# A change to a kernel

A Trainium2 kernel in raw Bass. Each change is traced through the code before it is run; then its result is given, and at the end why.

## The inputs

From the reference program:

~~~python
D_MODEL = 1024
BATCH = 1
SEQ = 256
DEPTH = 1
DEC_BATCH = 8
DEC_SEQ = 4
PAST_LEN = 256
PAGE_SIZE = 128
HEAD_DIM = 64
GROUP_WIDTH = D_MODEL // 2
GROUP_HEADS = GROUP_WIDTH // HEAD_DIM
N_KV_HEADS = 2 * GROUP_HEADS
MOBA_BLOCK = 256
MOBA_TOP_K = 3
Q_BLOCK = 128
ROPE_THETA = 10000.0
N_MEM = 256
MEM_HEADS = 4
MEM_HEAD_DIM = D_MODEL // MEM_HEADS
MEM_WIDTH = MEM_HEADS * MEM_HEAD_DIM
N_EXPERTS = 32
TOP_K = 4
D_FF = D_MODEL
SWIGLU_LIMIT = 7.0
SWIGLU_ALPHA = 1.702
EXPERT_BLOCK = 128
DEEPNORM_ALPHA = (2 * DEPTH) ** 0.25
DEEPNORM_BETA = (8 * DEPTH) ** -0.25
LN_EPS = 1e-5
RMS_EPS = 1e-6
ATT_SCALE = HEAD_DIM ** -0.5
F32 = jnp.float32
kernel_name = 'moba_stickbreak_hybrid_decode_step'
_drawn_inputs = setup_inputs
def setup_inputs(seed: int = 0) -> dict:
    key = jax.random.key(seed)
    ks = jax.random.split(key, 32)
    def nrm(i, shape, scale):
        return jax.random.normal(ks[i], shape, F32) * scale
    n_pages = PAST_LEN // PAGE_SIZE
    n_used = DEC_BATCH * n_pages
    n_phys = n_used + max(1, n_used // 4)
    page_table = jax.random.permutation(ks[0], n_phys)[:n_used].reshape(DEC_BATCH, n_pages).astype(jnp.int32)
    L, D, GW, E, F = DEPTH, D_MODEL, GROUP_WIDTH, N_EXPERTS, D_FF
    return {
        'x_prompt': nrm(1, (BATCH, SEQ, D), 1.0),
        'x_sample': nrm(2, (DEC_BATCH, DEC_SEQ, D), 1.0),
        'mem_prompt': nrm(3, (BATCH, N_MEM, D), 1.0),
        'cache_k': nrm(4, (L, n_phys, PAGE_SIZE, N_KV_HEADS, HEAD_DIM), 1.0),
        'cache_v': nrm(5, (L, n_phys, PAGE_SIZE, N_KV_HEADS, HEAD_DIM), 1.0),
        'cache_mem_k': nrm(6, (L, DEC_BATCH, N_MEM, MEM_HEADS, MEM_HEAD_DIM), 1.0),
        'cache_mem_v': nrm(7, (L, DEC_BATCH, N_MEM, MEM_HEADS, MEM_HEAD_DIM), 1.0),
        'page_table': page_table,
        'w_in': nrm(8, (L, D, 6 * GW), D ** -0.5),
        'g_moba': 1.0 + nrm(9, (L, GW), 0.02),
        'g_sb': 1.0 + nrm(10, (L, GW), 0.02),
        'w_out': nrm(11, (L, 2 * GW, D), (2 * GW) ** -0.5 * DEEPNORM_BETA),
        'ln1_g': 1.0 + nrm(12, (L, D), 0.02),
        'ln1_b': nrm(13, (L, D), 0.02),
        'w_mq': nrm(14, (L, D, MEM_WIDTH), D ** -0.5),
        'w_mkv': nrm(15, (L, D, 2 * MEM_WIDTH), D ** -0.5),
        'w_mo': nrm(16, (L, MEM_WIDTH, D), MEM_WIDTH ** -0.5 * DEEPNORM_BETA),
        'ln2_g': 1.0 + nrm(17, (L, D), 0.02),
        'ln2_b': nrm(18, (L, D), 0.02),
        'w_router': nrm(19, (L, D, E), D ** -0.5),
        'b_router': nrm(20, (L, E), 0.01),
        'w_gu': nrm(21, (L, E, D, 2 * F), D ** -0.5),
        'b_gu': nrm(22, (L, E, 2 * F), 0.02),
        'w_down': nrm(23, (L, E, F, D), F ** -0.5 * DEEPNORM_BETA),
        'b_down': nrm(24, (L, E, D), 0.02),
        'ln3_g': 1.0 + nrm(25, (L, D), 0.02),
        'ln3_b': nrm(26, (L, D), 0.02),
    }
def setup_inputs(seed=0):
    import zlib
    import numpy as np
    out = dict(_drawn_inputs(seed))
    spreads = {}
    factors = {'g_moba': 8.354,
     'g_sb': 3.744,
     'b_gu': 8.0,
     'b_down': 6.235,
     'ln3_g': 7.882,
     'ln3_b': 7.864,
     'b_router': 3.424}
    for name, (base, spread) in spreads.items():
        noise = np.random.default_rng([zlib.crc32(name.encode()), seed]).standard_normal(out[name].shape)
        drawn = base * np.exp(spread * noise) if base else spread * noise
        out[name] = __import__('jax').numpy.asarray(drawn.astype(out[name].dtype))
    for name, factor in factors.items():
        out[name] = (out[name] * factor).astype(out[name].dtype)
    return out
~~~

## The kernel

This version passes the check below. Parts that the changes do not touch are left out, as marked.

~~~python
from contextlib import ExitStack
import concourse.bass as bass
from concourse import mybir
F32 = mybir.dt.float32
BF16 = mybir.dt.bfloat16
I32 = mybir.dt.int32
U32 = mybir.dt.uint32
ALU = mybir.AluOpType
ACT = mybir.ActivationFunctionType
AX = mybir.AxisListType.X
P = 128
D = 1024
KB = D // P
# ... lines 14 to 16 left out
T = NPT + NS
# ... lines 18 to 21 left out
HD = 64
# ... lines 23 to 27 left out
ALPHA = 2.0 ** 0.25
LN_EPS, RMS_EPS = 1e-5, 1e-6
NE = 32
TOPK = 4
CAP = 32
REPS = P // CAP
MORE = 8
MAX_BLOCKS = 4 * T // CAP + NE
LIMIT, SW_ALPHA = 7.0, 1.702
# ... lines 37 to 39 left out
FIRST = 2
GROUP = 5
SLOT = 2048
LATE = 4
KEEP = 12240
EARLY = 6
WIDE = 9
# ... lines 47 to 53 stand in the diff
SUMS = (("tri", 128), ("one", 128), ("one1024", 128))
_at = 0
for _name, _n in RESIDENT + TABLES + SUMS:
    CONST[_name] = (_at, _n)
    _at += _n
TABLES_AT, SUMS_AT = CONST["cos"][0], CONST["tri"][0]
CONST_W = _at
def const_table():
    import numpy as np
    c = np.zeros((P, CONST_W), np.float32)
    def put(name, a):
        at, n = CONST[name]
        c[: a.shape[0], at:at + n] = a
# ... lines 67 to 94 left out
    put("eye4", np.tile(np.eye(32), (4, 1)))
    put("steps", CAP * np.arange(MORE + 2)[None, :].repeat(P, 0))
    rest = NE - FIRST
    odd = list(range(1, rest, 2))
# ... lines 99 to 105 stand in the diff
    items += [("w", "k", i) for i in range(4)] + [("w", "q", i) for i in range(4)] + [("w", "v", i) for i in range(3)]
    items += [("mem",), ("w", "v", 3)] + [item for i in range(3) for item in (("w", "mv", i), ("ck", i))]
# ... lines 108 to 117 left out
def build(nc, A, O):
    ctx = ExitStack()
    with ctx:
        def sb(name, shape, dt=F32):
            return ctx.enter_context(nc.sbuf_tensor(name, shape, dt))
        def sem(name):
            return ctx.enter_context(nc.semaphore(name))
        ring = sb("ring", [P, ALL * SLOT])
        keep = sb("keep", [P, KEEP])
        bank = [ctx.enter_context(nc.psum_tensor(f"bank{i}", [P, 512], F32)) for i in range(8)]
        RESIDENT_AT = 11008
        TABLES_IN, SUMS_IN = EARLY * SLOT, LAST_SLOT * SLOT + 1600
        def C(name, a=0, b=None, rows=P):
            at, n = CONST[name]
            home, at = ((keep, RESIDENT_AT + at) if at < TABLES_AT else (ring, TABLES_IN + at - TABLES_AT) if at < SUMS_AT
                        else (ring, SUMS_IN + at - SUMS_AT))
            return home[0:rows, at + a:at + (n if b is None else b)]
        def carve(base, at, *shape):
            n = 1
            for s in shape:
                n *= s
            v = base[:, at:at + n]
            if len(shape) == 2:
                v = v.rearrange("p (a b) -> p a b", a=shape[0])
            elif len(shape) == 3:
                v = v.rearrange("p (a b c) -> p a b c", a=shape[0], b=shape[1])
            return v
# ... lines 145 to 186 left out
        L0 = LAST_SLOT * SLOT
# ... lines 188 to 200 left out
        nxf = ring[:, L0 + 504:L0 + 536]
        REST = NE - FIRST
        expert_id, key_base = ring[0:NE, L0 + 536:L0 + 537], ring[0:NE, L0 + 540:L0 + 540 + REST]
        key = ring[0:NE, L0 + 572:L0 + 572 + REST]
        own_s, cmp_s = ring[0:NE, L0 + 604:L0 + 604 + REST], ring[0:NE, L0 + 636:L0 + 636 + REST]
# ... lines 206 to 219 stand in the diff
        rankm = carve(keep, 7584, 3, NE)
        gate_s = carve(keep, 7680, 256)
# ... lines 222 to 232 stand in the diff
        lgs = keep[:, 8448:8448 + T]
        bgu = keep[0:96, 9984:9984 + 1024].bitcast(BF16)
        R0 = RESIDENT_AT + TABLES_AT
        gpick = carve(keep, R0, 3, P)
        w_router = carve(keep, R0, KB, NE)
        small = keep[:, R0 + 384:R0 + 416]
        eps_small = keep[:, R0 + 416:R0 + 419]
        vec = keep[:, R0 + 420:R0 + 460]
# ... lines 241 to 249 stand in the diff
        tables_in = sem("tables_in")
        vec_in = sem("vec_in")
# ... lines 252 to 256 left out
        chunk_used = sem("chunk_used")
# ... lines 258 to 261 left out
        pool_step = sem("pool_step")
        zeroed = sem("zeroed")
        eps_ready = sem("eps_ready")
        var_ready = sem("var_ready")
        rstd_ready = sem("rstd_ready")
# ... lines 267 to 272 stand in the diff
        out_read = [sem(f"out_read{i}") for i in range(2)]
        s_stick = sem("s_stick")
        centered = sem("centered")
        rms_done = sem("rms_done")
        moe_dve = sem("moe_dve")
# ... lines 278 to 298 left out
        late_in = sem("late_in")
# ... lines 300 to 304 left out
        first_picked = sem("first_picked")
        seated = sem("seated")
        order_full = sem("order_full")
        order_read = sem("order_read")
        bias_used = sem("bias_used")
# ... lines 310 to 316 stand in the diff
        picked = sem("picked")
        token_full = sem("token_full")
        gather_read = sem("gather_read")
        gather_turned = sem("gather_turned")
# ... lines 321 to 326 stand in the diff
        act_turned = sem("act_turned")
        actT_ready = sem("actT_ready")
        sel_turned = sem("sel_turned")
        selT_ready = sem("selT_ready")
        down_done = sem("down_done")
        y_ready = sem("y_ready")
        comb = sem("comb")
        added = sem("added")
# ... lines 335 to 367 left out
        def place_sample_out(eng, copy, quad, g):
# ... lines 369 to 371 left out
            for hh in range(2):
                rows = slice(HD * hh, HD * hh + HD)
# ... lines 374 to 393 left out
        COMB_BANK = (4, 5, 6, 7)
        LAST_BANK = (COMB_BANK, (0, 1, 3, 2))
        def quarter(ap, j):
            return ap.rearrange("p (g n) -> p g n", g=2)[:, :, 256 * j:256 * j + 256]
        def eps_col(eps, rows=P):
# ... lines 399 to 440 left out
        def _(pe):
# ... lines 442 to 450 left out
            def turn_blocks(name, pieces):
                ps, full = open_fill(name)
                at = 0
                for src in pieces:
                    rows, cols = src.shape[0], src.shape[1]
# ... lines 456 to 508 left out
            def score(p):
# ... lines 510 to 514 left out
                for q0, n_keys, at in ((0, P, 0), (P, 256, P)):
                    for hh in range(2):
                        rows = slice(HD * hh, HD * hh + HD)
# ... lines 518 to 679 left out
            def part_sum(ps, src, m, n):
                rows = slice(32 * (m % 4), 32 * (m % 4) + 32)
# ... lines 682 to 695 left out
            def norm_parts(n, kind):
# ... lines 697 to 699 left out
                for m0 in (0, 4):
# ... lines 701 to 705 left out
                    if n == 1:
                        for m in range(m0, m0 + 4):
                            rows = slice(32 * (m % 4), 32 * (m % 4) + 32)
# ... lines 709 to 886 left out
            pe.sem_inc(x2_used, 1)
            pe.sem_inc(picked, 1)
            pe.sem_inc(bias_used, 1)
            pe.wait_ge(moe_ready, 1)
# ... lines 891 to 899 stand in the diff
                combine_samples(2)
                for c in range(2):
                    for j in range(REPS):
# ... lines 903 to 908 stand in the diff
                    for j in range(REPS):
                        if LAST_BANK[c][j] == 2:
                            pe.wait_ge(added, n * 5 + 2)
# ... lines 912 to 945 stand in the diff
            def chunk_arrived(turn, at, j):
                i = CHUNKS_E * at + j
                uses = GROUP * CHUNKS_E // ALL
                pe.wait_ge(slot_in[i % ALL], turn * (16 * uses) + 16 * (i // ALL + 1))
                return chunk_slot(i)
            def expert_block(turn, at):
                n = pe.snap(blocks_done)
                pe.wait_ge(bias_ready, n + 1)
                for j in range(REPS):
                    last = pe.matmul(bank[1][CAP * j:CAP * j + CAP, :], ebias[0:96, :], quarter(bgu, j), start=True, stop=False)
                last.then_inc(bias_used, 1)
                pe.wait_ge(xg_ready, n + 1)
                for k in range(KB):
# ... lines 959 to 962 left out
                    if k < KB - 1:
                        last.then_inc(chunk_used, 1)
                last.then_inc(gu_done, 1)
# ... lines 966 to 971 stand in the diff
                pe.wait_ge(act_ready, n + 1)
                for i in range(2):
                    last = pe.transpose(bank[1][:, P * i:P * i + P], act_s[:, P * i:P * i + P], C("ident"))
                last.then_inc(act_turned, 1)
                pe.wait_ge(gates_picked, n + 1)
                turn_sel().then_inc(sel_turned, 1)
                turn_gathered(n + 1)
                pe.wait_ge(added, n * 5 + 2)
                pe.wait_ge(actT_ready, n + 1)
                for i in range(4):
# ... lines 982 to 987 left out
                    if i < 3:
                        last.then_inc(chunk_used, 1)
                last.then_inc(down_done, 1)
                pe.reg_add(blocks_done, blocks_done, 1)
            def expert(turn, at, place):
# ... lines 993 to 1000 stand in the diff
                for q in range(GROUP):
                    expert(turn, FIRST + q, turn * GROUP + FIRST + q)
            n = pe.snap(blocks_done)
            pe.wait_ge(y_ready, n + 1)
            pe.wait_ge(selT_ready, n + 1)
            pe.wait_ge(added, n * 5 + 1)
            combine_last(n)
        @block.sync
        def _(sp):
            sp.dma_start(C("ident"), A["consts"][:, 0:P]).then_inc(const_in, 16)
# ... lines 1011 to 1114 left out
        def _(pool):
            done = [0]
            def step(ins):
                done[0] += 1
                ins.then_inc(pool_step, 1)
            def settle():
                pool.wait_ge(pool_step, done[0])
            rows = [("g_moba", 0, 4), ("g_sb", 4, 4), ("ln1_g", 8, 8), ("ln1_b", 16, 8), ("ln2_g", 24, 8), ("ln2_b", 32, 8)]
# ... lines 1123 to 1184 left out
            pool.tensor_copy(tri16, C("tri")).then_inc(zeroed, 1)
            pool.tensor_copy(one16, C("one")).then_inc(zeroed, 1)
            pool.tensor_copy(tri4.rearrange("p (j n) -> p j n", j=REPS),
                             C("tri", 0, NS, NS).unsqueeze(1).broadcast_to([NS, REPS, NS])).then_inc(zeroed, 1)
# ... lines 1189 to 1191 left out
                step(pool.tensor_copy(ebias_src[32 * i:32 * i + 32, :], C("eye4", 0, 32)[32 * i:32 * i + 32, :]))
                settle()
            pool.sem_inc(moe_ready, 1)
            await_fill(pool, ("sq part", 1))
            for j in range(REPS):
                pool.dma_start(y_s[NE * j:NE * j + NE, :], A["b_down"][0][:, 256 * j:256 * j + 256]).then_inc(late_in, 16)
            pool.wait_ge(mean_ready, 2)
            mean_pair = mean_s.unsqueeze(1).broadcast_to([P, 2, T])
            for h in (2, 3):
                y = yT[:, 2 * h:2 * h + 2, :]
                pool.tensor_tensor(y, y, mean_pair, ALU.subtract).then_inc(centered, 1)
            pool.wait_ge(route_ready, 2)
            blocks_done = pool.alloc_register("pool_blocks")
            pool.reg_mov(blocks_done, 0)
# ... lines 1206 to 1241 stand in the diff
            expert_block(pool.value_load(order[0:1, NE - 1:NE], min_val=0, max_val=NE - 1), 0)
            pool.wait_ge(ln3_in, 16 * (2 + 2 * REPS))
            pool.wait_ge(fin_norm, 1)
            pool.tensor_tensor(acc[:, 0, 0:512], acc[:, 0, 0:512], ln3[:, 0, 0:512], ALU.mult).then_inc(fin_pool, 1)
            pool.wait_ge(fin_pool, 1)
            pool.tensor_tensor(acc[:, 0, 0:512], acc[:, 0, 0:512], ln3[:, 1, 0:512], ALU.add).then_inc(fin_pool, 1)
# ... lines 1248 to 1251 left out
        def _(act):
            done, exps, sticks = [0], [0], [0]
            def step(ins):
                done[0] += 1
                ins.then_inc(act_step, 1)
            def settle():
                act.wait_ge(act_step, done[0])
            def copy(out, in_, scale=1.0):
                return act.activation(out, in_, ACT.Copy, scale=scale)
# ... lines 1261 to 1432 left out
            def layer_norm(n, kind, out, gamma, beta, mid, between):
# ... lines 1434 to 1445 left out
                for m in range(KB):
                    act.wait_ge(norm_mul, 4 * n + m // 2 + 1)
                    act.activation(out[:, m, :], yT[:, m, :], ACT.Identity, bias=vec[:, beta + m:beta + m + 1],
                                   scale=vec[:, gamma + m:gamma + m + 1]).then_inc(norm_done, 1)
# ... lines 1450 to 1504 left out
            def token_tile(n, whole, samples, scale):
# ... lines 1506 to 1508 left out
                if c < 2:
                    return copy(whole[:, c, 512 * h:512 * h + 512], ps[:, :], scale)
                return copy(samples, ps[:, 0:256], scale)
            for n in range(len(TOKEN_TILES)):
# ... lines 1513 to 1526 stand in the diff
                last = token_tile(n, tok, tok2, 1.0)
            last.then_inc(y_ready, 1)
            act.wait_ge(route_ready, 2)
            def expert_block():
# ... lines 1531 to 1546 stand in the diff
                act.wait_ge(fin_var, i)
                act.activation(small[:, 24 + c:25 + c], small[:, 24 + c:25 + c], ACT.Sqrt).then_inc(fin_root, 1)
            final_root(1, 0)
            act.wait_ge(fin_scale, 1)
            for h in range(2):
                x = acc[:, 0, 512 * h:512 * h + 512]
                act.activation(x, x, ACT.Identity, bias=small[:, 28:29], scale=small[:, 24:25]).then_inc(fin_norm, 1)
# ... lines 1554 to 1556 left out
            for j in range(REPS):
                act.dma_start(O["y_sample"][:, 256 * j:256 * j + 256], acc2[NS * j:NS * j + NS, :]).then_inc(y_stored, 16)
        @block.vector
        def _(dve):
            done, fronts, exps, logs = [0], [0], [0], [0]
            def step(ins):
                done[0] += 1
                ins.then_inc(dve_step, 1)
            def settle():
                dve.wait_ge(dve_step, done[0])
# ... lines 1567 to 1637 left out
                    step(dve.tensor_tensor_scan(out[:, a:b][:, ::-1], src, C("zero").broadcast_to([P, b - a]), 0.0, ALU.add, ALU.add))
# ... lines 1639 to 1868 left out
            step(dve.tensor_scalar(key_base, C("iota", FIRST, NE, NE), -1.0, 64.0, ALU.mult, ALU.add))
# ... lines 1870 to 1872 left out
            dve.tensor_tensor(lgs, ps[:, 0:T], rstd, ALU.mult).then_inc(read_sem(("lg part",)), 1)
# ... lines 1874 to 1876 left out
                step(dve.tensor_tensor_scan(sum_row[:, 0:n], row, C("zero", rows=1).broadcast_to([1, n]), 0.0, ALU.add, ALU.add))
# ... lines 1878 to 1885 left out
            dve.tensor_scalar(small[:, 0:3], top[:, :, 0:1].rearrange("p c a -> p (c a)"), -1.0, None, ALU.mult).then_inc(router_go, 1)
# ... lines 1887 to 1891 left out
            step(dve.tensor_tensor(eq, C("iota", 0, NE).unsqueeze(1).broadcast_to([P, 3 * TOPK, NE]),
                                   topf.unsqueeze(2).broadcast_to([P, 3 * TOPK, NE]), ALU.is_equal))
# ... lines 1894 to 1903 left out
            dve.tensor_tensor(over, ps[0:NE, 96:128].unsqueeze(2).broadcast_to([NE, NE, MORE]),
                              C("steps", 1, MORE + 1, NE).unsqueeze(1).broadcast_to([NE, NE, MORE]), ALU.is_gt).then_inc(read_sem(("rank",)), 1)
            await_read(dve, ("rank",))
            settle()
            step(dve.tensor_reduce(nxf[0:NE, :], over, AX, ALU.add))
            settle()
# ... lines 1910 to 1923 stand in the diff
            settle()
            step(dve.tensor_tensor(own_s, C("ident", FIRST, NE, NE), key, ALU.mult))
            step(dve.tensor_reduce(own_count, count_s, AX, ALU.add))
# ... lines 1927 to 1933 left out
            dve.tensor_scalar(seat_s, C("seat", 0, REST, NE), place, None, ALU.is_equal).then_inc(seated, 1)
# ... lines 1935 to 1945 left out
            step(dve.scalar_tensor_tensor(gpick[:, 2, :].rearrange("p (j e) -> p j e", j=REPS),
                                          C("diag4").rearrange("p (j e) -> p j e", j=REPS), 0.0,
                                          gates[:, 2, :].unsqueeze(1).broadcast_to([P, REPS, NE]), ALU.is_ge, ALU.mult))
            settle()
            dve.sem_inc(gates_ready, 1)
            ps = bank[1]
# ... lines 1952 to 1958 stand in the diff
            running_sum(nblk_row, NE)
            settle()
            step(copy(before_at[0:1, :], sum_row))
            settle()
# ... lines 1963 to 1980 stand in the diff
                for i in range(5):
                    dve.wait_ge(comb, n * 5 + i + 1)
                    add_output(i)
            def expert_block():
                n = dve.snap(blocks_done)
                dve.wait_ge(gu_done, n + 1)
                dve.tensor_scalar(gate_s, bank[1][:, 0:256], LIMIT, None, ALU.min).then_inc(sig_in, 1)
                dve.tensor_scalar(up_s, bank[1][:, 256:512], LIMIT, -LIMIT, ALU.min, ALU.max).then_inc(moe_dve, 1)
                dve.wait_ge(moe_dve, n * 2 + 2)
                dve.wait_ge(sig_in, n + 1)
                dve.scalar_tensor_tensor(up_s, up_s, 1.0, gate_s, ALU.add, ALU.mult).then_inc(moe_dve, 1)
# ... lines 1992 to 2000 stand in the diff
                return small[:, 16 + 2 * c:18 + 2 * c]
            def final_add(c):
                for j in range(REPS):
                    dve.wait_ge(comb, n * 5 + 1 + REPS * c + j + 1)
# ... lines 2005 to 2018 left out
            def final_apply(c, i, x, gamma, beta):
# ... lines 2020 to 2023 left out
                dve.scalar_tensor_tensor(x, x, small[:, 24 + c:25 + c], beta, ALU.mult, ALU.add).then_inc(fin_ready, 1)
            dve.wait_ge(added, n * 5 + 1)
            dve.wait_ge(comb, n * 5 + 1)
            dve.tensor_tensor(acc2, acc2, bank[2][:, 256:512], ALU.add).then_inc(added, 1)
            dve.wait_ge(added, n * 5 + 2)
# ... lines 2029 to 2033 left out
            dve.scalar_tensor_tensor(square, mean, mean, square, ALU.mult, ALU.add).then_inc(fin_part, 1)
# ... lines 2035 to 2082 left out
~~~

## The check

Each version is built for the chip and then run in the instruction-level simulator with its race detector on. The run must end, and the outputs must be finite and agree with the reference within bounds. A version can fail by a data race, a semaphore race, a deadlock, NaN or inf, wrong values, a read of memory that it has not written, or a refusal by the build. The simulator fills memory that was never written with NaN and refuses most reads of bytes that still belong to an earlier tile. The race detector takes semaphore waits and drains, with what follows from them, as order. Queue order serves between TensorE's matmuls and transposes, except in the row-tile case below; on another engine it does not order a compute instruction's write after an earlier compute instruction's read, whatever the distance. It also counts as data races, when nothing orders them, two engines on one PSUM bank and 32-partition quadrant, reads included; two matmuls from different row tiles of one tiling mode into one bank and quadrant; and two Pool instructions in which different Q7 cores both read or both write the same 16 partitions, the cores being counted from each operand's start partition. A wait on an engine's compute instruction covers its earlier compute instructions. Most reads of SBUF or PSUM bytes last written under another tensor's name are refused, padding included.

## Change 1, to the kernel above

~~~diff
--- before.py
+++ after.py
@@ -47,7 +47,7 @@
 LAST_SLOT = ALL - 1
 ROT = 4
 CONST = {}
-RESIDENT = (("ident", 128), ("slot4", 128), ("diag4", 128), ("iota", 32), ("eye4", 32), ("steps", MORE + 2), ("zero", 1),
+RESIDENT = (("ident", 128), ("slot4", 128), ("diag4", 128), ("iota", 64), ("eye4", 32), ("steps", MORE + 2), ("zero", 1),
             ("seat", 30))
 TABLES = (("cos", T), ("sin", T), ("causal", 3 * 128), ("strict", 128), ("strict_add", 128), ("new_causal", 64),
           ("new_strict", 64), ("new_strict_add", 64), ("one512", 128))
@@ -99,7 +99,7 @@
     middle = rest // 4 - 1
     places = odd[middle:-1] + odd[:middle] + list(range(rest - 2, -1, -2)) + [odd[-1]]
     put("seat", np.argsort(places)[None, :].repeat(P, 0))
-    put("iota", np.arange(32)[None, :].repeat(P, 0))
+    put("iota", np.arange(64)[None, :].repeat(P, 0))
     return c
 def plan_items():
     items = [("xp",), ("xs",)]
@@ -206,14 +206,19 @@
         seat_s, count_s = ring[0:NE, L0 + 668:L0 + 668 + REST], ring[0:NE, L0 + 700:L0 + 700 + NE]
         own_key, place, own_count = (ring[0:NE, L0 + 732 + i:L0 + 733 + i] for i in range(3))
         nblk_row, sum_row = ring[0:1, L0 + 736:L0 + 768], ring[0:1, L0 + 768:L0 + 800]
-        total_f = ring[0:1, L0 + 800:L0 + 801]
+        total_f = ring[0:1, L0 + 800:L0 + 802]
+        passes_f = ring[0:1, L0 + 804:L0 + 804 + FIRST]
         acc = carve(keep, 0, 2, D)
         acc2 = keep[:, 2048:2304]
         tok = carve(keep, 2304, 2, D)
         tok2 = keep[:, 4352:4608]
         selT = carve(keep, 4608, 3 * P)
-        pick = carve(keep, 4992, 3, CAP)
-        group_mean = keep[:, 5120:5120 + P]
+        pick = carve(keep, 4992, 3, 2 * CAP)
+        group_mean = keep[:, 5184:5184 + P]
+        selT2 = carve(keep, 5312, 3 * P)
+        gate2, sig2, up2, act2 = (carve(keep, 5696 + 256 * i, 256) for i in range(4))
+        y2_s = carve(keep, 6720, 256)
+        xg_both = carve(keep, 6976, 512)
         order = keep[:, 7488:7520].bitcast(I32)
         nblk_at = keep[:, 7520:7552].bitcast(I32)
         before_at = keep[:, 7552:7584].bitcast(I32)
@@ -222,11 +227,11 @@
         sig_s = carve(keep, 7936, 256)
         up_s = carve(keep, 8192, 256)
         act_s = carve(keep, 8448, 256)
-        actT = carve(keep, 8704, 2, P)
-        xg_s = carve(keep, 8960, 256)
-        xgT = carve(keep, 9216, KB, CAP)
-        y_s = carve(keep, 9472, 256)
-        first_pick = carve(keep, 9728, 3, CAP)
+        actT = carve(keep, 8704, 4, P)
+        xg_s = xg_both[:, 0:256]
+        xgT = carve(keep, 9216, 2 * KB, CAP)
+        y_s = carve(keep, 9728, 256)
+        first_pick = carve(keep, 8768, 3, 2 * CAP)
         eq = carve(keep, 7680, 3 * TOPK, NE)
         eqg = carve(keep, 8064, 3 * TOPK, NE)
         over = carve(keep, 8064, NE, MORE)[0:NE]
@@ -241,9 +246,10 @@
         gates = carve(keep, R0 + 460, 3, NE)
         rcol = keep[:, R0 + 556:R0 + 559]
         gcol = keep[:, R0 + 560:R0 + 563]
+        rcol2 = keep[:, R0 + 598:R0 + 601]
         ebias = keep[:, R0 + 564:R0 + 580].bitcast(BF16)
         ebias_src = keep[:, R0 + 580:R0 + 596].bitcast(BF16)
-        total_blocks = keep[0:1, R0 + 596:R0 + 597].bitcast(I32)
+        rest_blocks, first_passes = (keep[0:1, R0 + 596 + i:R0 + 597 + i].bitcast(I32) for i in range(2))
         ln3, ln3_s = carve(ring, 4 * SLOT, 2, D), carve(ring, 5 * SLOT, 2, 256)
         const_in = sem("const_in")
         pages_in = sem("pages_in")
@@ -267,6 +273,7 @@
         router_in = sem("router_in")
         mean_ready = sem("mean_ready")
         token_acc = sem("token_acc")
+        rank_taken = sem("rank_taken")
         roped = sem("roped")
         stick_ready = sem("stick_ready")
         scores_read = [sem(f"scores_read{i}") for i in range(2)]
@@ -310,7 +317,6 @@
         route_ready = sem("route_ready")
         gates_ready = sem("gates_ready")
         bias_ready = sem("bias_ready")
-        rank_taken = sem("rank_taken")
         x2_used = sem("x2_used")
         moe_ready = sem("moe_ready")
         sel_ready = sem("sel_ready")
@@ -321,6 +327,17 @@
         gates_picked = sem("gates_picked")
         xg_ready = sem("xg_ready")
         gu_done = sem("gu_done")
+        pair_sig_in = sem("pair_sig_in")
+        pair_sig = sem("pair_sig")
+        pair_dve = sem("pair_dve")
+        pair_act = sem("pair_act")
+        pair_turned = sem("pair_turned")
+        pair_selT = sem("pair_selT")
+        pair_gates = sem("pair_gates")
+        pair_y = sem("pair_y")
+        pair_comb = sem("pair_comb")
+        pair_added = sem("pair_added")
+        pair_step = sem("pair_step")
         sig_in = sem("sig_in")
         sig_ready = sem("sig_ready")
         act_ready = sem("act_ready")
@@ -891,9 +908,9 @@
             pe.wait_ge(route_ready, 2)
             blocks_done = pe.alloc_register("pe_blocks")
             pe.reg_mov(blocks_done, 0)
-            def combine_part(c, j, at, col):
+            def combine_part(c, j, at, col, sel=selT, y=y_s):
                 rows = slice(CAP * j, CAP * j + CAP)
-                return pe.matmul(bank[at][:, col:col + 256], selT[rows, P * c:P * c + P], y_s[rows, :], start=True, stop=True)
+                return pe.matmul(bank[at][:, col:col + 256], sel[rows, P * c:P * c + P], y[rows, :], start=True, stop=True)
             def combine_samples(at):
                 pe.matmul(bank[at][:, 256:512], selT[:, 2 * P:3 * P], y_s, start=True, stop=True).then_inc(comb, 1)
             def combine():
@@ -903,6 +920,13 @@
                         last = combine_part(c, j, COMB_BANK[j], 256 * c)
                         if c:
                             last.then_inc(comb, 1)
+            def combine_other():
+                pe.matmul(bank[2][:, 256:512], selT2[:, 2 * P:3 * P], y2_s, start=True, stop=True).then_inc(pair_comb, 1)
+                for c in range(2):
+                    for j in range(REPS):
+                        last = combine_part(c, j, COMB_BANK[j], 256 * c, selT2, y2_s)
+                        if c:
+                            last.then_inc(pair_comb, 1)
             def combine_last(n):
                 combine_samples(2)
                 for c in range(2):
@@ -912,34 +936,45 @@
                         combine_part(c, j, LAST_BANK[c][j], 0).then_inc(comb, 1)
                 pe.wait_ge(fin_part, 1)
                 pe.matmul(bank[3][:, 256:258], group_mean, small[:, 20:22], start=True, stop=True).then_inc(fin_sum, 1)
-            def gather_rows(whole, samples, chosen):
+            def gather_rows(whole, samples, chosen, b):
+                at, own = 256 * b, slice(CAP * b, CAP * b + CAP)
                 for c in range(2):
                     for j in range(REPS):
-                        pe.matmul(bank[0][CAP * j:CAP * j + CAP, 0:256], chosen[:, c, :], whole[:, c, 256 * j:256 * j + 256],
-                                  start=(c == 0), stop=False)
+                        pe.matmul(bank[0][CAP * j:CAP * j + CAP, at:at + 256], chosen[:, c, own],
+                                  whole[:, c, 256 * j:256 * j + 256], start=(c == 0), stop=False)
                 for j in range(REPS):
                     rows = slice(NS * j, NS * j + NS)
-                    last = pe.matmul(bank[0][CAP * j:CAP * j + CAP, 0:256], chosen[rows, 2, :], samples[rows, :],
+                    last = pe.matmul(bank[0][CAP * j:CAP * j + CAP, at:at + 256], chosen[rows, 2, own], samples[rows, :],
                                      start=False, stop=True)
-                last.then_inc(picked, 1)
+                return last
             def gather(n):
                 pe.wait_ge(sel_ready, n + 1)
-                gather_rows(tok, tok2, pick)
+                gather_rows(tok, tok2, pick, 0).then_inc(picked, 1)
+            def gather_pair(n):
+                pe.wait_ge(sel_ready, n + 1)
+                gather_rows(tok, tok2, pick, 0)
+                gather_rows(tok, tok2, pick, 1).then_inc(picked, 1)
             def turn_gathered(n):
                 pe.wait_ge(gather_read, n + 1)
                 for i in range(2):
                     last = pe.transpose(bank[0][:, 256 + P * i:256 + P * i + P], xg_s[:, P * i:P * i + P], C("ident"))
                 last.then_inc(gather_turned, 1)
-            def turn_sel():
+            def turn_gathered_pair(n):
+                pe.wait_ge(gather_read, n + 1)
+                for i in range(4):
+                    last = pe.transpose(bank[0][:, P * i:P * i + P], xg_both[:, P * i:P * i + P], C("ident"))
+                last.then_inc(gather_turned, 1)
+            def turn_sel(at=3):
                 for c in range(3):
-                    last = pe.transpose(bank[3][:, P * c:P * c + P], gpick[:, c, :], C("ident"))
+                    last = pe.transpose(bank[at][:, P * c:P * c + P], gpick[:, c, :], C("ident"))
                 return last
             def gather_first():
                 pe.wait_ge(first_picked, 1)
                 pe.wait_ge(token_acc, len(TOKEN_TILES))
-                gather_rows(acc, acc2, first_pick)
+                gather_rows(acc, acc2, first_pick, 0)
+                gather_rows(acc, acc2, first_pick, 1).then_inc(picked, 1)
             gather_first()
-            turn_gathered(0)
+            turn_gathered_pair(0)
             pe.wait_ge(gates_ready, 1)
             turn_sel().then_inc(sel_turned, 1)
             pe.wait_ge(order_read, 1)
@@ -966,6 +1001,7 @@
                 pe.wait_ge(y_ready, n + 1)
                 pe.wait_ge(selT_ready, n + 1)
                 pe.wait_ge(added, n * 5 + 1)
+                pe.wait_ge(pair_added, pairs_added)
                 pe.wait_ge(late_in, 16 * LATE)
                 combine()
                 gather(n + 1)
@@ -993,8 +1029,72 @@
                 n_blocks = pe.value_load(nblk_at[0:1, bass.ds(place, 1)], min_val=1, max_val=MORE + 1)
                 with pe.Fori(0, n_blocks):
                     expert_block(turn, at)
+            GU_BANK = (1, 3)
+            def expert_pair(at):
+                n = pe.snap(blocks_done)
+                pe.wait_ge(bias_ready, n + 1)
+                pe.wait_ge(selT_ready, n + 1)
+                for b in range(2):
+                    for j in range(REPS):
+                        last = pe.matmul(bank[GU_BANK[b]][CAP * j:CAP * j + CAP, :], ebias[0:96, :], quarter(bgu, j),
+                                         start=True, stop=False)
+                last.then_inc(bias_used, 1)
+                pe.wait_ge(xg_ready, n + 1)
+                for k in range(KB):
+                    w = chunk_arrived(0, at, k)
+                    for b in range(2):
+                        for j in range(REPS):
+                            last = pe.matmul(bank[GU_BANK[b]][CAP * j:CAP * j + CAP, :], xgT[:, KB * b + 4 * (k % 2) + k // 2, :],
+                                             quarter(w, j), start=False, stop=(k == KB - 1))
+                    if k < KB - 1:
+                        last.then_inc(chunk_used, 1)
+                    if k == 3:
+                        pe.wait_ge(gates_picked, n + 1)
+                        pe.wait_ge(y_ready, n + 1)
+                        pe.wait_ge(pair_added, n * 5 + 1)
+                        turn_sel(2).then_inc(pair_turned, 1)
+                last.then_inc(gu_done, 1)
+                pe.wait_ge(pair_selT, n + 1)
+                pe.wait_ge(added, n * 5 + 1)
+                pe.wait_ge(pair_added, n * 5 + 1)
+                pe.wait_ge(late_in, 16 * LATE)
+                combine()
+                gather_pair(n + 1)
+                pe.wait_ge(act_ready, n + 1)
+                for i in range(2):
+                    pe.transpose(bank[1][:, P * i:P * i + P], act_s[:, P * i:P * i + P], C("ident"))
+                pe.wait_ge(pair_act, n + 1)
+                for i in range(2):
+                    last = pe.transpose(bank[1][:, 256 + P * i:256 + P * i + P], act2[:, P * i:P * i + P], C("ident"))
+                last.then_inc(act_turned, 1)
+                turn_gathered_pair(n + 1)
+                pe.wait_ge(added, n * 5 + 2)
+                pe.wait_ge(actT_ready, n + 1)
+                for i in range(4):
+                    w = chunk_arrived(0, at, KB + i).rearrange("p (r n) -> p r n", r=2)
+                    for r in range(2):
+                        f = 2 * i + r
+                        for b in range(2):
+                            for j in range(REPS):
+                                last = pe.matmul(bank[2 + b][CAP * j:CAP * j + CAP, 0:256],
+                                                 actT[:, 2 * b + r, CAP * i:CAP * i + CAP], w[:, r, 256 * j:256 * j + 256],
+                                                 start=(f == 0), stop=(f == KB - 1))
+                    if i < 3:
+                        last.then_inc(chunk_used, 1)
+                last.then_inc(down_done, 1)
+                pe.wait_ge(pair_gates, n + 1)
+                pe.wait_ge(xg_ready, n + 2)
+                turn_sel(0).then_inc(sel_turned, 1)
+                pe.wait_ge(pair_y, n + 1)
+                pe.wait_ge(added, n * 5 + 6)
+                combine_other()
+                pe.reg_add(blocks_done, blocks_done, 1)
             for at in range(FIRST):
-                expert(0, at, at)
+                n_passes = pe.value_load(nblk_at[0:1, at:at + 1], min_val=1, max_val=MORE // 2 + 1)
+                with pe.Fori(0, n_passes):
+                    expert_pair(at)
+            n = pe.snap(blocks_done)
+            pairs_added = pe.snap(n * 5 + 1)
             pe.wait_ge(order_ready, 1)
             with nc.Fori(0, (NE - FIRST) // GROUP, engines=bass.OrderedEngineSet([pe.engine]), hint_back_edge=True,
                          head_slot={pe.engine: 0}) as turn:
@@ -1206,36 +1306,73 @@
             base = done[0]
             def expert_block(e, block):
                 n = pool.snap(blocks_done)
+                m = pool.snap(singles_done)
                 pool.wait_ge(picked, n + 1)
-                pool.wait_ge(pool_step, n * 9 + base)
+                pool.wait_ge(pool_step, m * 9 + base)
                 pool.tensor_tensor(rcol, rankm[:, :, bass.ds(e, 1)].rearrange("p c a -> p (c a)"),
                                    C("steps")[:, bass.ds(block, 1)].broadcast_to([P, 3]), ALU.subtract).then_inc(pool_step, 1)
-                pool.wait_ge(pool_step, n * 9 + base + 1)
+                pool.wait_ge(pool_step, m * 9 + base + 1)
                 pool.sem_inc(rank_taken, 1)
                 for c in range(3):
-                    pool.tensor_scalar(pick[:, c, :], C("slot4", 0, CAP), rcol[:, c:c + 1], None, ALU.is_equal).then_inc(pool_step, 1)
-                pool.wait_ge(pool_step, n * 9 + base + 4)
+                    pool.tensor_scalar(pick[:, c, 0:CAP], C("slot4", 0, CAP), rcol[:, c:c + 1], None, ALU.is_equal).then_inc(pool_step, 1)
+                pool.wait_ge(pool_step, m * 9 + base + 4)
                 pool.sem_inc(sel_ready, 1)
                 pool.wait_ge(bias_used, n + 1)
                 pool.tensor_copy(ebias[0:96, :], ebias_src[0:96, bass.ds(e, 1)].broadcast_to([96, CAP])).then_inc(pool_step, 1)
-                pool.wait_ge(pool_step, n * 9 + base + 5)
+                pool.wait_ge(pool_step, m * 9 + base + 5)
                 pool.sem_inc(bias_ready, 1)
                 pool.wait_ge(sel_turned, n + 1)
                 pool.tensor_copy(gcol, gates[:, :, bass.ds(e, 1)].rearrange("p c a -> p (c a)")).then_inc(pool_step, 1)
-                pool.wait_ge(pool_step, n * 9 + base + 6)
+                pool.wait_ge(pool_step, m * 9 + base + 6)
                 pool.sem_inc(rank_taken, 1)
                 for c in range(3):
                     pool.tensor_scalar(gpick[:, c, :], C("diag4" if c == 2 else "slot4"), rcol[:, c:c + 1], gcol[:, c:c + 1],
                                        ALU.is_equal, ALU.mult).then_inc(pool_step, 1)
-                pool.wait_ge(pool_step, n * 9 + base + 9)
+                pool.wait_ge(pool_step, m * 9 + base + 9)
                 pool.sem_inc(gates_picked, 1)
                 pool.reg_add(blocks_done, blocks_done, 1)
+                pool.reg_add(singles_done, singles_done, 1)
             def expert(e, at):
                 n_blocks = pool.value_load(nblk_at[0:1, bass.ds(at, 1)], min_val=1, max_val=MORE + 1)
                 with pool.Fori(0, n_blocks) as i:
                     expert_block(e, i)
+            def expert_pair(e, first):
+                n = pool.snap(blocks_done)
+                taken = n * 13
+                ranks = rankm[:, :, bass.ds(e, 1)].rearrange("p c a -> p (c a)")
+                pool.wait_ge(picked, n + 1)
+                for b, r in ((0, rcol), (1, rcol2)):
+                    pool.tensor_tensor(r, ranks, C("steps")[:, bass.ds(first + b, 1)].broadcast_to([P, 3]),
+                                       ALU.subtract).then_inc(pair_step, 1)
+                pool.wait_ge(pair_step, taken + 2)
+                pool.sem_inc(rank_taken, 1)
+                for c in range(3):
+                    pool.tensor_scalar(pick[:, c, :], C("iota"), rcol[:, c:c + 1], None, ALU.is_equal).then_inc(pair_step, 1)
+                pool.wait_ge(pair_step, taken + 5)
+                pool.sem_inc(sel_ready, 1)
+                pool.wait_ge(bias_used, n + 1)
+                pool.tensor_copy(ebias[0:96, :], ebias_src[0:96, bass.ds(e, 1)].broadcast_to([96, CAP])).then_inc(pair_step, 1)
+                pool.wait_ge(pair_step, taken + 6)
+                pool.sem_inc(bias_ready, 1)
+                pool.wait_ge(sel_turned, n + 1)
+                pool.tensor_copy(gcol, gates[:, :, bass.ds(e, 1)].rearrange("p c a -> p (c a)")).then_inc(pair_step, 1)
+                pool.wait_ge(pair_step, taken + 7)
+                for b, (r, ready) in enumerate(((rcol, gates_picked), (rcol2, pair_gates))):
+                    if b:
+                        pool.wait_ge(pair_turned, n + 1)
+                    pool.sem_inc(rank_taken, 1)
+                    for c in range(3):
+                        pool.tensor_scalar(gpick[:, c, :], C("diag4" if c == 2 else "slot4"), r[:, c:c + 1], gcol[:, c:c + 1],
+                                           ALU.is_equal, ALU.mult).then_inc(pair_step, 1)
+                    pool.wait_ge(pair_step, taken + 10 + 3 * b)
+                    pool.sem_inc(ready, 1)
+                pool.reg_add(blocks_done, blocks_done, 1)
             with pool.Fori(0, FIRST) as e:
-                expert(e, e)
+                n_passes = pool.value_load(nblk_at[0:1, bass.ds(e, 1)], min_val=1, max_val=MORE // 2 + 1)
+                with pool.Fori(0, n_passes) as i:
+                    expert_pair(e, i * 2)
+            singles_done = pool.alloc_register("pool_singles")
+            pool.reg_mov(singles_done, 0)
             pool.wait_ge(order_ready, 1)
             with pool.Fori(FIRST, NE) as at:
                 expert(pool.value_load(order[0:1, bass.ds(at, 1)], min_val=0, max_val=NE - 1), at)
@@ -1513,14 +1650,17 @@
                 token_tile(n, acc, acc2, ALPHA).then_inc(token_acc, 1)
             blocks_done = act.alloc_register("act_blocks")
             act.reg_mov(blocks_done, 0)
-            def gathered(n, scale=1.0):
+            def gathered(n, width, scale=1.0):
                 act.wait_ge(picked, n + 2)
-                copy(xg_s, bank[0][:, 0:256], scale).then_inc(gather_read, 1)
+                copy(xg_both[:, 0:width], bank[0][:, 0:width], scale).then_inc(gather_read, 1)
             def turned(n):
                 act.wait_ge(gather_turned, n + 1)
-                copy(xgT, bank[0][:, 256:512].rearrange("p (a b) -> p a b", b=CAP)).then_inc(xg_ready, 1)
-            gathered(0, 1.0 / ALPHA)
-            turned(0)
+                copy(xgT[:, 0:KB, :], bank[0][:, 256:512].rearrange("p (a b) -> p a b", b=CAP)).then_inc(xg_ready, 1)
+            def turned_pair(n):
+                act.wait_ge(gather_turned, n + 1)
+                copy(xgT, bank[0][:, :].rearrange("p (a b) -> p a b", b=CAP)).then_inc(xg_ready, 1)
+            gathered(0, 512, 1.0 / ALPHA)
+            turned_pair(0)
             act.wait_ge(sel_turned, 1)
             copy(selT, bank[3][:, 0:3 * P]).then_inc(selT_ready, 1)
             for n in range(len(TOKEN_TILES)):
@@ -1531,16 +1671,36 @@
                 n = act.snap(blocks_done)
                 act.wait_ge(sig_in, n + 1)
                 act.activation(sig_s, gate_s, ACT.Sigmoid, scale=SW_ALPHA).then_inc(sig_ready, 1)
-                gathered(n + 1)
+                gathered(n + 1, 256)
                 act.wait_ge(act_turned, n + 1)
-                copy(actT, bank[1][:, 0:256].rearrange("p (a b) -> p a b", b=P)).then_inc(actT_ready, 1)
+                copy(actT[:, 0:2, :], bank[1][:, 0:256].rearrange("p (a b) -> p a b", b=P)).then_inc(actT_ready, 1)
                 turned(n + 1)
                 act.wait_ge(sel_turned, n + 2)
                 copy(selT, bank[3][:, 0:3 * P]).then_inc(selT_ready, 1)
                 act.wait_ge(down_done, n + 1)
                 copy(y_s, bank[2][:, 0:256]).then_inc(y_ready, 1)
                 act.reg_add(blocks_done, blocks_done, 1)
-            with act.Fori(0, act.value_load(total_blocks, min_val=NE, max_val=MAX_BLOCKS)):
+            def expert_pair():
+                n = act.snap(blocks_done)
+                act.wait_ge(pair_turned, n + 1)
+                copy(selT2, bank[2][:, 0:3 * P]).then_inc(pair_selT, 1)
+                act.wait_ge(sig_in, n + 1)
+                act.activation(sig_s, gate_s, ACT.Sigmoid, scale=SW_ALPHA).then_inc(sig_ready, 1)
+                act.wait_ge(pair_sig_in, n + 1)
+                act.activation(sig2, gate2, ACT.Sigmoid, scale=SW_ALPHA).then_inc(pair_sig, 1)
+                gathered(n + 1, 512)
+                act.wait_ge(act_turned, n + 1)
+                copy(actT, bank[1][:, :].rearrange("p (a b) -> p a b", b=P)).then_inc(actT_ready, 1)
+                turned_pair(n + 1)
+                act.wait_ge(down_done, n + 1)
+                copy(y2_s, bank[2][:, 0:256]).then_inc(pair_y, 1)
+                copy(y_s, bank[3][:, 0:256]).then_inc(y_ready, 1)
+                act.wait_ge(sel_turned, n + 2)
+                copy(selT, bank[0][:, 0:3 * P]).then_inc(selT_ready, 1)
+                act.reg_add(blocks_done, blocks_done, 1)
+            with act.Fori(0, act.value_load(first_passes, min_val=FIRST, max_val=MAX_BLOCKS)):
+                expert_pair()
+            with act.Fori(0, act.value_load(rest_blocks, min_val=NE - FIRST, max_val=MAX_BLOCKS)):
                 expert_block()
             act.preload_act_table_set("sqrt_and_others")
             def final_root(i, c):
@@ -1910,14 +2070,20 @@
             step(dve.tensor_scalar(rankm, rankm, -1.0, None, ALU.add))
             step(dve.tensor_scalar(nxf[0:NE, :], nxf[0:NE, :], 1.0, None, ALU.add))
             settle()
-            step(copy(nblk_at[0:1, 0:FIRST], nxf[0:1, 0:FIRST]))
-            step(dve.tensor_reduce(total_f, nxf[0:1, :], AX, ALU.add))
-            settle()
-            step(copy(total_blocks, total_f))
+            step(dve.tensor_reduce(passes_f, over[0:1, 0:FIRST, 1:MORE:2], AX, ALU.add))
+            step(dve.tensor_reduce(total_f[:, 0:1], nxf[0:1, FIRST:NE], AX, ALU.add))
+            settle()
+            step(dve.tensor_scalar(passes_f, passes_f, 1.0, None, ALU.add))
+            step(copy(rest_blocks, total_f[:, 0:1]))
+            settle()
+            step(copy(nblk_at[0:1, 0:FIRST], passes_f))
+            step(dve.tensor_reduce(total_f[:, 1:2], passes_f, AX, ALU.add))
+            settle()
+            step(copy(first_passes, total_f[:, 1:2]))
             settle()
             dve.sem_inc(route_ready, 1)
-            dve.tensor_tensor(first_pick, C("slot4", 0, CAP).unsqueeze(1).broadcast_to([P, 3, CAP]),
-                              rankm[:, :, 0:1].broadcast_to([P, 3, CAP]), ALU.is_equal).then_inc(first_picked, 1)
+            dve.tensor_tensor(first_pick, C("iota").unsqueeze(1).broadcast_to([P, 3, 2 * CAP]),
+                              rankm[:, :, 0:1].broadcast_to([P, 3, 2 * CAP]), ALU.is_equal).then_inc(first_picked, 1)
             counts = nxf[0:NE, FIRST:NE]
             step(dve.scalar_tensor_tensor(key, counts, 64.0, key_base, ALU.mult, ALU.add))
             step(dve.tensor_tensor(count_s, C("ident", 0, NE, NE), nxf[0:NE, :], ALU.mult))
@@ -1952,7 +2118,7 @@
             dve.wait_ge(order_full, 1)
             step(copy(order[0:1, FIRST:NE], ps[0:1, 0:REST]))
             step(copy(nblk_at[0:1, FIRST:NE], ps[0:1, NE:NE + REST]))
-            step(copy(nblk_row[:, 0:FIRST], nxf[0:1, 0:FIRST]))
+            step(copy(nblk_row[:, 0:FIRST], passes_f))
             dve.tensor_copy(nblk_row[:, FIRST:NE], ps[0:1, NE:NE + REST]).then_inc(order_read, 1)
             dve.wait_ge(order_read, 1)
             settle()
@@ -1963,18 +2129,20 @@
             dve.sem_inc(order_ready, 1)
             dve.wait_ge(token_acc, len(TOKEN_TILES))
             dve.sem_inc(added, 1)
+            dve.sem_inc(pair_added, 1)
             dve.wait_ge(x2_used, 1)
             dve.tensor_scalar(group_mean.rearrange("p (j n) -> p j n", j=REPS), C("eye4").unsqueeze(1).broadcast_to([P, REPS, NS]),
                               1.0 / REPS, None, ALU.mult).then_inc(moe_dve, 1)
             dve.wait_ge(moe_dve, 1)
             blocks_done = dve.alloc_register("dve_blocks")
             dve.reg_mov(blocks_done, 0)
+            def added_to(i):
+                return acc[:, 0:2, 256 * (i - 1):256 * i], bank[COMB_BANK[i - 1]][:, :].rearrange("p (c n) -> p c n", c=2)
             def add_output(i):
                 if i == 0:
                     a, ps = acc2, bank[2][:, 256:512]
                 else:
-                    a = acc[:, 0:2, 256 * (i - 1):256 * i]
-                    ps = bank[COMB_BANK[i - 1]][:, :].rearrange("p (c n) -> p c n", c=2)
+                    a, ps = added_to(i)
                 dve.tensor_tensor(a, a, ps, ALU.add).then_inc(added, 1)
             def add_outputs(n):
                 dve.wait_ge(added, n * 5 + 1)
@@ -1992,9 +2160,43 @@
                 dve.wait_ge(moe_dve, n * 2 + 3)
                 dve.wait_ge(sig_ready, n + 1)
                 dve.tensor_tensor(act_s, up_s, sig_s, ALU.mult).then_inc(act_ready, 1)
+                dve.wait_ge(pair_added, pairs_added)
                 add_outputs(n)
                 dve.reg_add(blocks_done, blocks_done, 1)
-            with dve.Fori(0, dve.value_load(total_blocks, min_val=NE, max_val=MAX_BLOCKS)):
+            def expert_pair():
+                n = dve.snap(blocks_done)
+                dve.wait_ge(gu_done, n + 1)
+                dve.tensor_scalar(gate_s, bank[1][:, 0:256], LIMIT, None, ALU.min).then_inc(sig_in, 1)
+                dve.tensor_scalar(gate2, bank[3][:, 0:256], LIMIT, None, ALU.min).then_inc(pair_sig_in, 1)
+                dve.tensor_scalar(up_s, bank[1][:, 256:512], LIMIT, -LIMIT, ALU.min, ALU.max).then_inc(moe_dve, 1)
+                dve.tensor_scalar(up2, bank[3][:, 256:512], LIMIT, -LIMIT, ALU.min, ALU.max).then_inc(pair_dve, 1)
+                dve.wait_ge(moe_dve, n * 2 + 2)
+                dve.wait_ge(sig_in, n + 1)
+                dve.scalar_tensor_tensor(up_s, up_s, 1.0, gate_s, ALU.add, ALU.mult).then_inc(moe_dve, 1)
+                dve.wait_ge(pair_dve, n * 2 + 1)
+                dve.wait_ge(pair_sig_in, n + 1)
+                dve.scalar_tensor_tensor(up2, up2, 1.0, gate2, ALU.add, ALU.mult).then_inc(pair_dve, 1)
+                dve.wait_ge(moe_dve, n * 2 + 3)
+                dve.wait_ge(sig_ready, n + 1)
+                dve.tensor_tensor(act_s, up_s, sig_s, ALU.mult).then_inc(act_ready, 1)
+                dve.wait_ge(pair_dve, n * 2 + 2)
+                dve.wait_ge(pair_sig, n + 1)
+                dve.tensor_tensor(act2, up2, sig2, ALU.mult).then_inc(pair_act, 1)
+                add_outputs(n)
+                dve.wait_ge(added, n * 5 + 6)
+                for i in range(5):
+                    dve.wait_ge(pair_comb, n * 5 + i + 1)
+                    if i == 0:
+                        a, ps = acc2, bank[2][:, 256:512]
+                    else:
+                        a, ps = added_to(i)
+                    dve.tensor_tensor(a, a, ps, ALU.add).then_inc(pair_added, 1)
+                dve.reg_add(blocks_done, blocks_done, 1)
+            with dve.Fori(0, dve.value_load(first_passes, min_val=FIRST, max_val=MAX_BLOCKS)):
+                expert_pair()
+            n = dve.snap(blocks_done)
+            pairs_added = dve.snap(n * 5 + 1)
+            with dve.Fori(0, dve.value_load(rest_blocks, min_val=NE - FIRST, max_val=MAX_BLOCKS)):
                 expert_block()
             n = dve.snap(blocks_done)
             def moments(c):
~~~

### Trace

1. Hunks in order.
- `RESIDENT` and `put("iota")`: iota goes from 32 to 64 columns, so `TABLES_AT` and R0 move.
- Carves: `total_f` takes 2 columns and `passes_f` is new at L0+804. `pick` and `first_pick` become 64 wide. `group_mean`, `y_s`, `first_pick` and `xg_s` move; `selT2`, `gate2`, `sig2`, `up2`, `act2`, `y2_s` and `xg_both` are new; `actT` and `xgT` double.
- `rcol2`; `total_blocks` splits into `rest_blocks` and `first_passes`.
- Semaphores: eleven `pair_*` added, `rank_taken` moved.
- PE: `combine_other`, `gather_rows` with b, `gather_pair`, `turn_gathered_pair`, `turn_sel(at)`, `expert_pair` on banks 0 to 7, `pairs_added`.
- Pool: `singles_done` (m) for `pool_step`; `expert_pair` with `pair_step`.
- ACT: widths, `turned_pair`, `expert_pair`, two loops.
- DVE: pass counts, 64-wide `first_pick`, `added_to`, `expert_pair`, `pairs_added`.

2. Space in `keep`. pick 4992–5184, group_mean –5312, selT2 –5696, four 256s –6720, y2_s –6976, xg_both –7488, where `order` starts. actT 8704–9216, xgT –9728, y_s –9984, where `bgu` starts. first_pick is 8768–8960; lgs ends at 8448+288 = 8736. Among the printed carves it overlaps only actT, first written after `act_turned`, long after `gather_first`. TABLES_AT = 128·3+64+32+10+1+30 = 521, R0 = 11529, and rcol2 ends at R0+601 = 12130 < 12240. No carve collides among the printed ones.

3. Could the moved buffers hit earlier data in 5184–7488? `group_mean` waits `x2_used`. `pick` waits `picked` 1 and `xg_both` waits `picked` 2; PE raises both after `pe.sem_inc(x2_used, 1)`. The remaining new buffers there are written later still. The y_s DMA goes to 9728, formerly first_pick's place; earlier tenants of it are in left-out lines, so nothing is decided there.

4. Pass counts. `over[.., m]` is count > 32(m+1). `1:MORE:2` takes m = 1,3,5,7, thresholds 64, 128, 192, 256, so passes = 1+that, at most 5 = MORE//2+1. `over` still holds its values: only `rankm` and `nxf` change before the reduce. A `settle()` stands between each dependent pair. The highest steps index is 4·2+1 = 9, and the table has 10 columns. `nblk_row` gets passes too, right for `before_at`, because a pass raises `chunk_used` 7+3 times as a block does. That agrees.

5. `picked` handshake. It starts at 1, and `gather_first` makes it 2 with one increment on b=1. Pool pair 0 waits 1, pair 1 waits 2. `gather_pair(1)` waits `sel_ready` 2, and then `picked` is 3, which `gathered(1, 512)` awaits. Would Pool pair 0 hold this up? It needs `pair_turned` 1, issued at k == 3 before that gather, so no cycle. After the last pair, Pool's single writes only columns 0:32 of pick; the PE also gathers the stale half, finite data whose xgT half no single reads.

6. Pool counters: 2+3+1+1+3+3 = 13 = `n * 13`; waits at +2, +5, +6, +7, +10, +13 fit. Singles keep 9 per block under m, untouched by pairs. Every Pool operand in the pair starts at partition 0, so no two cores swap partitions.

7. Bank 0. Both gather groups start in all quadrants. The second start clears the bits of the first, but b=0 is already complete and, by the Trainium skill on PSUM, only bits are cleared, not data. The 32-row matmuls take row tile j into quadrant j only, for both b. `turn_gathered_pair` waits `gather_read` n+2 before overwriting. `turn_sel(0)` waits `xg_ready` n+2, after ACT's read. The next gather comes after `selT_ready`, covering ACT's selT read. Closed, pair to single included, since the single waits `selT_ready` n+1 before `gather`.

8. Banks 1 and 3. Who last read bank 3 before the bias matmuls? On trip 0 it is ACT's selT copy, and on later trips the y_s copy, which precedes selT on ACT; `pe.wait_ge(selT_ready, n + 1)` covers both. Transposes into bank 1 wait `act_ready` and `pair_act`, after DVE's clamps; the latter also frees bank 3 for the down matmuls. ACT's actT read precedes `actT_ready`, which PE awaits before going round.

9. Bank 2. `turn_sel(2)` waits `y_ready` n+1, covering the initial token copies and the earlier y2_s copy, and `pair_added` n·5+1, covering DVE's last pair read. `combine()` writes columns 256:512 only after `pair_selT`. Down waits `added` n·5+2, after DVE's sample add. `combine_other` waits `pair_y`, ACT's read, and `added` n·5+6. Banks 4–7 take row tile j in bank COMB_BANK[j] only, and `added` n·5+6 and `pair_added` n·5+1 separate users.

10. Is a DVE add to acc in pair n+1 ordered after the pair add of n? DVE has no direct wait on `pair_added` in the pair. It waits `comb`, and PE issued that combine only after `pe.wait_ge(pair_added, n * 5 + 1)` with the new n, i.e. all five adds. Order follows transitively. Inside a trip `dve.wait_ge(added, n * 5 + 6)` orders the second set. Singles wait `pairs_added` = 5·pairs+1, exactly the total with the initial increment.

11. Other reuse. sig2, gate2, up2: ACT waits `pair_sig_in`, DVE waits `pair_dve` n·2+1 and +2 and `pair_sig`; the next clamp follows `gu_done`, after PE saw `pair_act`. moe_dve keeps 1+2n. selT2 is rewritten after `pair_turned`, later on PE than the previous `combine_other`. y_s and y2_s wait `down_done`. selT waits `sel_turned` n+2. gpick's second fill waits `pair_turned`; the next waits `sel_turned`.

12. Values. Transpose i = 2b+h puts feature 256j+128h at index 8b+4h+j; k = 2j+h gives `KB * b + 4 * (k % 2) + k // 2`. actT 2b+r with columns 32i matches f = 2i+r. b=0: bank 1, act_s, bank 2, y2_s, with gpick from rcol in selT2. b=1: bank 3, y_s, rcol2, selT. The pairing is consistent, and the last y_s is added by the first single's `combine()`.

13. Deadlock walk for a trip. ACT first waits `pair_turned` (PE at k==3), which needs `gates_picked`, Pool only. ACT then waits `sig_in`, from DVE after `gu_done`. PE's transposes wait DVE, which waits the sigmoids, issued before `gathered`. `act_turned` precedes `turn_gathered_pair`, whose `gather_read` ACT raised before. `sel_turned` follows `down_done` on PE as ACT waits them. No cycle.

14. Weighing: every traced count and hand-off closes. The riskiest new access is bank 2, shared by turn, combine, down and pair combine, closed by `pe.wait_ge(pair_selT, n + 1)` and `pe.wait_ge(pair_y, n + 1)`. What remains open is earlier tenancy of moved buffers in left-out lines. The forecast is a pass.

Verdict before the run: it passes the check (chance of passing: 82 in 100).

### Result

The version passed the check. It also gave the right result on a Trainium2 chip.

## Why change 1 passed

A near version failed with a data race:

~~~text
PsumBankConflict: PSUM bank conflict (core 0): Activation READ(bank2) and the earlier PE WRITE(bank2) both use PSUM bank 2, partitions 0-31, and nothing orders them: the earlier instruction is PE instruction #1608 and engine Activation is only synchronized with PE instructions through #1605.
Prior Instruction I-2276 :  PE Matmult out=[dt.float32@bank2_set+256:[[512, 128], [1, 128]]] in=[dt.float32@keep_set+11008:[[12240, 128], [1, 128]], dt.float32@keep_set+11785:[[12240, 128], [1, 128]]] start_tensor_calc=True stop_tensor_calc=True is_transpose=True tile_size=(128, 128) tile_position=(0, 0)  update:S[sel_turned]++1
[cut]
~~~

From that version to this one (the hunks that bear on the fault; 3 others are left out):

~~~diff
--- before.py
+++ after.py
@@ -969,8 +969,4 @@
                     last = pe.transpose(bank[at][:, P * c:P * c + P], gpick[:, c, :], C("ident"))
                 return last
-            def turn_sel_beside():
-                for c in range(2):
-                    pe.transpose(bank[3][:, 256 + P * c:256 + P * c + P], gpick[:, c, :], C("ident"))
-                return pe.transpose(bank[2][:, 256:256 + P], gpick[:, 2, :], C("ident"))
             def gather_first():
                 pe.wait_ge(first_picked, 1)
@@ -1087,7 +1084,7 @@
                 last.then_inc(down_done, 1)
                 pe.wait_ge(pair_gates, n + 1)
-                turn_sel_beside().then_inc(sel_turned, 1)
+                pe.wait_ge(xg_ready, n + 2)
+                turn_sel(0).then_inc(sel_turned, 1)
                 pe.wait_ge(pair_y, n + 1)
-                pe.wait_ge(xg_ready, n + 2)
                 pe.wait_ge(added, n * 5 + 6)
                 combine_other()
@@ -1700,6 +1697,5 @@
                 copy(y_s, bank[3][:, 0:256]).then_inc(y_ready, 1)
                 act.wait_ge(sel_turned, n + 2)
-                copy(selT[:, 0:256], bank[3][:, 256:512])
-                copy(selT[:, 256:384], bank[2][:, 256:384]).then_inc(selT_ready, 1)
+                copy(selT, bank[0][:, 0:3 * P]).then_inc(selT_ready, 1)
                 act.reg_add(blocks_done, blocks_done, 1)
             with act.Fori(0, act.value_load(first_passes, min_val=FIRST, max_val=MAX_BLOCKS)):
~~~

The easiest place to break was the second gate turn, issued straight after `down_done`, while ACT still has to read both down banks through `copy(y2_s, bank[2][:, 0:256])` and `copy(y_s, bank[3][:, 0:256])`.

The near version put that turn into banks 3 and 2 (`turn_sel_beside`). Its message names the third transpose, into bank 2 from column 256 with `sel_turned`, against an Activation read of bank 2. ACT was ordered only through PE #1605 and the transpose is #1608. That read is likely the `y2_s` copy, and #1605 likely the matmul that raises `down_done`. The columns are disjoint, but the bank and quadrant are one. That rule comes from the check and the message, and the PSUM page states it for the chip too.

Here `turn_sel(0)` writes bank 0, and `pe.wait_ge(xg_ready, n + 2)` now stands before it, so ACT's last read of bank 0 in `turned_pair` has finished. ACT reads the result with `copy(selT, bank[0][:, 0:3 * P])` after `sel_turned`.

Bank 2 is next written by PE after `pe.wait_ge(pair_y, n + 1)`. Bank 3 is next written after `pe.wait_ge(selT_ready, n + 1)`, later on ACT than the `y_s` copy. The near version on a chip: not run.

The trace in hindsight. The forecast was right. Steps 7, 8 and 9 decided it: the `xg_ready` wait for bank 0, `selT_ready` for bank 3 and `pair_y` for bank 2 are the orders the near version lacked or did not use for its turn.

Step 2 is false in "No carve collides among the printed ones": `eq` (7680 to 8064) shares bytes with `gate_s` and `sig_s`, `lgs` (8448 to 8736) shares them with `act_s`, and the step itself overlaps `first_pick` with `actT`. Its sums recount correctly.

Step 3 left the earlier tenants of the bytes from 9728 open on left-out lines. The pass settles that for the simulator, and the chip run gave the right result.

To carry over. When a paired block adds a second transpose near the down outputs, check by PSUM bank and quadrant, not by column, that the other engine's last read of that bank is awaited before the write.
